# Placement of the gathered-row accumulators in scratch, and ordering of the indirect cell fetches on the Pool queue

A Trainium2 kernel in raw Bass, reviewed for correctness before it was run.

## The reference

~~~python
import jax, jax.numpy as jnp
from jax import lax
import numpy as np
D_MODEL = 1024
BATCH = 1
SEQ = 512
DEPTH = 2
CHUNK = 64
D_MIX = D_MODEL
D_CONV = D_MIX // 2
D_POOL = D_MIX - D_CONV
CONV_HEADS = 8
CONV_WIDTH = 31
POOL_WINDOWS = (2, 4, 8, 16)
N_POOL_GROUPS = len(POOL_WINDOWS)
POOL_GROUP = D_POOL // N_POOL_GROUPS
D_IN = 2 * D_CONV + D_POOL
PEER_HEADS = 8
N_KEYS = 128
N_EXPERTS = N_KEYS * N_KEYS
D_KEY = 256
D_HALF = D_KEY // 2
PEER_TOPK = 16
PEER_BLOCK = 128
EPS = 1e-6
kernel_name = "hybrid_conv_pool_peer_encoder"
def rmsnorm(x, g):
    xf = x.astype(jnp.float32)
    y = xf * lax.rsqrt(jnp.mean(xf * xf, axis=-1, keepdims=True) + EPS)
    return (y * g.astype(jnp.float32)).astype(x.dtype)
def modulate(h, shift, scale):
    return h * (1 + scale[:, None, :]) + shift[:, None, :]
def conv_mixer(z_val, z_gate, w_dw, b_dw, ln_g, ln_b):
    u = z_val * jax.nn.sigmoid(z_gate)
    y = lax.conv_general_dilated(
        u, w_dw[:, None, :], window_strides=(1,),
        padding=[(CONV_WIDTH - 1, 0)],
        dimension_numbers=("NWC", "WIO", "NWC"),
        feature_group_count=D_CONV) + b_dw
    yf = y.astype(jnp.float32)
    mu = jnp.mean(yf, axis=-1, keepdims=True)
    var = jnp.mean(jnp.square(yf - mu), axis=-1, keepdims=True)
    yn = (yf - mu) * lax.rsqrt(var + EPS) * ln_g.astype(jnp.float32) + ln_b.astype(jnp.float32)
    return jax.nn.silu(yn).astype(z_val.dtype)
def pool_mixer(z, w_grp, b_grp, scale):
    B, S, _ = z.shape
    zf = z.astype(jnp.float32)
    cs = jnp.cumsum(zf, axis=1)
    t1 = jnp.arange(1, S + 1, dtype=jnp.float32)[None, :, None]
    outs = []
    for g, w in enumerate(POOL_WINDOWS):
        sl = slice(g * POOL_GROUP, (g + 1) * POOL_GROUP)
        csg = cs[:, :, sl]
        lagged = jnp.pad(csg, ((0, 0), (w, 0), (0, 0)))[:, :S]
        cnt = jnp.minimum(t1, float(w))
        outs.append((csg - lagged) / cnt - zf[:, :, sl])
    p = jnp.concatenate(outs, axis=-1).astype(z.dtype).reshape(B, S, N_POOL_GROUPS, POOL_GROUP)
    y = jnp.einsum("bsgc,gcd->bsgd", p, w_grp) + b_grp
    return y.reshape(B, S, D_POOL) * scale
def peer(h, w_q, sub_keys, u_tab, v_tab):
    B, S, D = h.shape
    T = B * S
    hf = h.reshape(T, D)
    q = (hf @ w_q).reshape(T, PEER_HEADS, 2, D_HALF)
    s = jnp.einsum("thpd,hpkd->thpk", q, sub_keys).astype(jnp.float32)
    top_v, top_i = lax.top_k(s, PEER_TOPK)
    comb = (top_v[:, :, 0, :, None] + top_v[:, :, 1, None, :]).reshape(
        T, PEER_HEADS, PEER_TOPK * PEER_TOPK)
    best_v, best_j = lax.top_k(comb, PEER_TOPK)
    i1 = jnp.take_along_axis(top_i[:, :, 0], best_j // PEER_TOPK, axis=-1)
    i2 = jnp.take_along_axis(top_i[:, :, 1], best_j % PEER_TOPK, axis=-1)
    idx = (i1 * N_KEYS + i2).astype(jnp.int32)
    gate = jax.nn.softmax(best_v, axis=-1).astype(h.dtype)
    M = PEER_HEADS * PEER_TOPK
    nb = T // PEER_BLOCK
    xs = hf.reshape(nb, PEER_BLOCK, D)
    ids = idx.reshape(nb, PEER_BLOCK, M)
    gs = gate.reshape(nb, PEER_BLOCK, M)
    def block(args):
        xb, ib, gb = args
        a = jnp.einsum("tmd,td->tm", u_tab[ib], xb)
        wgt = gb * jax.nn.gelu(a, approximate=False)
        return jnp.einsum("tm,tmd->td", wgt, v_tab[ib])
    y = lax.map(block, (xs, ids, gs))
    return y.reshape(B, S, D)
def setup_inputs(seed: int = 0) -> dict:
    key = jax.random.key(seed)
    ks = jax.random.split(key, 24)
    f32 = jnp.float32
    D = D_MODEL
    def nrm(k, shape, scale):
        return jax.random.normal(k, shape, f32) * scale
    return {
        "x": nrm(ks[0], (BATCH, SEQ, D), 1.0),
        "c": nrm(ks[1], (BATCH, D), 1.0),
        "w_ada": nrm(ks[2], (DEPTH, D, 6 * D), 0.5 * D ** -0.5),
        "b_ada": nrm(ks[3], (DEPTH, 6 * D), 0.02),
        "norm1_g": 1.0 + nrm(ks[4], (DEPTH, D), 0.05),
        "norm2_g": 1.0 + nrm(ks[5], (DEPTH, D), 0.05),
        "w_in": nrm(ks[6], (DEPTH, D, D_IN), D ** -0.5),
        "w_out": nrm(ks[7], (DEPTH, D_MIX, D), D_MIX ** -0.5),
        "conv_w": nrm(ks[8], (DEPTH, CONV_WIDTH, D_CONV), CONV_WIDTH ** -0.5),
        "conv_b": nrm(ks[9], (DEPTH, D_CONV), 0.02),
        "conv_ln_g": 1.0 + nrm(ks[10], (DEPTH, D_CONV), 0.05),
        "conv_ln_b": nrm(ks[11], (DEPTH, D_CONV), 0.02),
        "pool_w": nrm(ks[12], (DEPTH, N_POOL_GROUPS, POOL_GROUP, POOL_GROUP), POOL_GROUP ** -0.5),
        "pool_b": nrm(ks[13], (DEPTH, N_POOL_GROUPS, POOL_GROUP), 0.02),
        "pool_scale": 1.0 + nrm(ks[14], (DEPTH, D_POOL), 0.1),
        "peer_wq": nrm(ks[15], (DEPTH, D, PEER_HEADS * D_KEY), D ** -0.5),
        "peer_keys": nrm(ks[16], (DEPTH, PEER_HEADS, 2, N_KEYS, D_HALF), D_HALF ** -0.5),
        "peer_u": nrm(ks[17], (DEPTH, N_EXPERTS, D), D ** -0.5),
        "peer_v": nrm(ks[18], (DEPTH, N_EXPERTS, D), (PEER_HEADS * PEER_TOPK) ** -0.5),
        "final_g": 1.0 + nrm(ks[19], (D,), 0.05),
    }
def reference(x, c, w_ada, b_ada, norm1_g, norm2_g, w_in, w_out, conv_w, conv_b,
              conv_ln_g, conv_ln_b, pool_w, pool_b, pool_scale, peer_wq, peer_keys,
              peer_u, peer_v, final_g):
    cond = jax.nn.silu(c)
    for l in range(DEPTH):
        mod = cond @ w_ada[l] + b_ada[l]
        sh1, sc1, g1, sh2, sc2, g2 = jnp.split(mod, 6, axis=-1)
        h = modulate(rmsnorm(x, norm1_g[l]), sh1, sc1)
        z = h @ w_in[l]
        ya = conv_mixer(z[..., :D_CONV], z[..., D_CONV:2 * D_CONV],
                        conv_w[l], conv_b[l], conv_ln_g[l], conv_ln_b[l])
        yb = pool_mixer(z[..., 2 * D_CONV:], pool_w[l], pool_b[l], pool_scale[l])
        mix = jnp.concatenate([ya, yb], axis=-1) @ w_out[l]
        x = x + g1[:, None, :] * mix
        h = modulate(rmsnorm(x, norm2_g[l]), sh2, sc2)
        x = x + g2[:, None, :] * peer(h, peer_wq[l], peer_keys[l], peer_u[l], peer_v[l])
    return rmsnorm(x, final_g)
_drawn_inputs = setup_inputs
def setup_inputs(seed=0):
    import zlib
    import numpy as np
    out = dict(_drawn_inputs(seed))
    spreads = {}
    factors = {'norm1_g': 3.355,
     'norm2_g': 8.0,
     'conv_b': 8.0,
     'conv_ln_g': 5.498,
     'conv_ln_b': 8.0,
     'pool_b': 8.0,
     'peer_wq': 2.858,
     'peer_keys': 2.828,
     'peer_u': 3.158,
     'peer_v': 2.842}
    for name, (base, spread) in spreads.items():
        noise = np.random.default_rng([zlib.crc32(name.encode()), seed]).standard_normal(out[name].shape)
        drawn = base * np.exp(spread * noise) if base else spread * noise
        out[name] = __import__('jax').numpy.asarray(drawn.astype(out[name].dtype))
    for name, factor in factors.items():
        out[name] = (out[name] * factor).astype(out[name].dtype)
    return out
~~~

## The kernel before

This version failed with a semaphore race:

~~~text
SemaphoreRace: DVE (I-10183) waits for semaphore $211 cells_landed0 >= 16, which can be met by Pool (I-5334) (incremented it to 16) and also by Pool (I-5414) (incremented it to 96): on hardware the wait may pass after either.
~~~

Parts that the change does not touch are left out, as marked.

~~~python
from contextlib import ExitStack
import concourse.bass as bass
from concourse import mybir
ALU = mybir.AluOpType
ACT = mybir.ActivationFunctionType
AX_X = mybir.AxisListType.X
F32 = mybir.dt.float32
F32R = mybir.dt.float32r
F16 = mybir.dt.float16
U32 = mybir.dt.uint32
I32 = mybir.dt.int32
P = 128
LOWEST = -3.4028234e38
GATE_UP = 16384.0
COL_NORM1, COL_NORM2, COL_BADA = 0, 8, 16
COL_CONVB, COL_LNG, COL_LNB, COL_POOLB, COL_POOLS, COL_CONVW = 64, 68, 72, 76, 80, 84
def hybrid_encoder(nc, x_in, c_in, ada_t, win_t, wout_t, wq_t, u_t, v_t, keys_in, poolw_in, small_in,
                   finalg_in, ident_in, out):
    DEPTH, N_ADA = ada_t.shape[0], ada_t.shape[1]
    D = ada_t.shape[3]
    KC = D // P
    LAST = DEPTH - 1
    T = x_in.shape[2]
    N_WIN, N_WOUT, N_WQ, N_U, N_V = (w.shape[1] for w in (win_t, wout_t, wq_t, u_t, v_t))
    CONV = N_WIN // 3
    TAPS = 31
    WINDOWS = (2, 4, 8, 16)
    HEADS, TOPK = N_WQ // 2, 16
    SEGS = 2 * HEADS
    TT = T // P
    EPS = 1e-6
    RING = 4
    SHARED = 4
    PE_TAPS = TAPS + SHARED
    OWN_LOW = N_WIN + 2
    SUM_LAG = 3
    TAPS_PER_LOW = 6
    GATED_AT = {18: 1, 32: 2, 48: 3}
    EARLY_LATER = 4
    LATER_SLOTS = 4
    UPAD, ZPAD = TAPS - 1, max(WINDOWS)
    stages, base = {}, 0
    for name, n in (("win", N_WIN), ("wout", N_WOUT), ("wq", N_WQ), ("u", N_U), ("v", N_V)):
        assert n % RING == 0
        stages[name] = base
        base += n
    CHUNKS = base
    ROUNDS = CHUNKS // RING
    NEXT_SLOTS = 8
    NEXT_FROM = 3
    NEXT_ROUNDS = (N_ADA - NEXT_SLOTS) // RING
    ADA_FIRST = 2 * KC
    LATER = N_ADA - ADA_FIRST
    ADA_EARLY = 2
    RETRIEVING = 14 * N_U // 32
    OWN = 96
    TD = T - OWN
    PICKS = HEADS * TOPK
    SPARE = P - OWN
    THIRDS = OWN // SPARE
    TURNS = PICKS - SPARE
    ROWS = 4
    TOK = 8
    GTOK = 64
    GBLOCKS = -(-TD // GTOK)
    TG = GBLOCKS * GTOK
    EARLY, LATE = RETRIEVING + 2 * RING, TG // TOK
    G_OF = [(GBLOCKS + 1) // 2, GBLOCKS // 2]
    ADD_FIRST = 6
    CELLS_AHEAD = 20
    PER_THIRD = TURNS // THIRDS // ROWS
    ADD_LAST = ADD_FIRST + TURNS // ROWS
    assert TURNS == THIRDS * SPARE and ROWS == RING and ADD_LAST < N_V // RING
    GCH = GTOK // TOK
    PER_BANK = 512 // P
    ga_dram = nc.dram_tensor("ga_scratch", [N_U, P, T], F32, kind="Internal").ap()
    g_dram = nc.dram_tensor("g_scratch", [GBLOCKS, P, N_U, GTOK], F32, kind="Internal").ap()
    ctx = ExitStack()
    with ctx:
        def sb(name, shape, dt=F32):
            return ctx.enter_context(nc.sbuf_tensor(name, shape, dt))
        def sem(name):
            return ctx.enter_context(nc.semaphore(name))
        x = sb("x", [P, KC, T])
        h = sb("h", [P, KC, T])
        h_hi = sb("h_hi", [P, KC, T], F32R)
        h_lo = sb("h_lo", [P, KC, T], F32R)
        ring = sb("ring", [P, RING, KC * P])
        w_hi = sb("w_hi", [P, 2, KC * P], F32R)
        w_lo = sb("w_lo", [P, 2, KC * P], F32R)
        v_hi = sb("v_hi", [P, 2, T], F32R)
        v_lo = sb("v_lo", [P, 2, T], F32R)
        norm_tmp = sb("norm_tmp", [P, 4, T])
        scratch = sb("scratch", [P, 32 * T])
        u_pad = sb("u_pad", [P, CONV, UPAD + T])
        z_pad = sb("z_pad", [P, CONV, ZPAD + T])
        keys = sb("keys", [P, SEGS * P])
        small = sb("small", [P, COL_CONVW + CONV * TAPS])
        ones = sb("ones", [P, P])
        ident = sb("ident", [P, P])
        iota_b = sb("iota_b", [P, P], F16)
        iota_f = sb("iota_f", [P, 16])
        inv_count = sb("inv_count", [P, 16])
        cond = sb("cond", [P, D])
        finalg = sb("finalg", [P, KC])
        mod_sum = sb("mod_sum", [P, N_ADA])
        mod = sb("mod", [P, N_ADA])
        coef = sb("coef", [P, 2, KC])
        row_base = sb("row_base", [P, 1])
        own_token = sb("own_token", [P, 1])
        def part(at, n):
            return scratch[:, at * T:(at + n) * T]
        mix = part(0, 8).rearrange("p (c t) -> p c t", t=T)
        sq = part(8, 8).rearrange("p (c t) -> p c t", t=T)
        conv_y = part(16, 4).rearrange("p (c t) -> p c t", t=T)
        pooled = part(20, 4).rearrange("p (c t) -> p c t", t=T)
        psum_a = part(24, 3)[:, 0:2 * (ZPAD + T)].rearrange("p (c t) -> p c t", t=ZPAD + T)
        conv_odd = part(27, 1)
        diag = norm_tmp[:, 0, :].rearrange("p (a t) -> p a t", t=P)
        sig = part(28, 2).rearrange("p (c t) -> p c t", t=T)
        poolw = part(30, 1).rearrange("p (g d) -> p g d", d=P)
        iota_i = part(31, 1)[:, 0:P].bitcast(I32)
        def tap(i):
            return part(8 + i // TT, 1)[:, i % TT * P:(i % TT + 1) * P] if i < TAPS else \
                part(31, 1)[:, (i - TAPS) * P:(i - TAPS + 1) * P]
        ada = part(16, 8).rearrange("p (s c) -> p s c", c=D)
        q_t = part(0, 16).rearrange("p (n t) -> p n t", t=T)
        ada_next = part(0, 2 * NEXT_SLOTS).rearrange("p (s c) -> p s c", c=D)
        scores = part(16, 16).rearrange("p (a s k) -> p a s k", a=TT, s=SEGS)
        g_out = part(0, 32).rearrange("p (b i t) -> p b i t", b=2, t=GTOK)
        ga_in = part(0, RING)[:, 0:RING * TG].rearrange("p (s t) -> p s t", t=TG)
        g_in = part(RING, RING)[:, 0:RING * TG].rearrange("p (s b t) -> p s b t", s=2, b=GBLOCKS)
        own_y = [part(26 + 2 * n, 2) for n in range(THIRDS)]
        folds = [part(22, 1)[:, n * OWN:(n + 1) * OWN] for n in range(THIRDS)]
        v_rows = v_t.rearrange("l e p d -> (l e p) d")
        ga_cells = ga_dram.rearrange("e p t -> (e p t)").unsqueeze(1)
        u_flat, z_flat = (t[:, :, :].rearrange("p c t -> p (c t)") for t in (u_pad, z_pad))
        own_rows = [u_flat[:, 0:D], u_flat[:, D:2 * D], z_flat[:, 0:D], part(24, 2)]
        picked = [z_flat[:, D + n * PICKS:D + (n + 1) * PICKS] for n in range(3)]
        i1_t, i2_t, ghi_t, glo_t = (keys[:, n * T:n * T + TG] for n in range(4))
        keys_v = keys[:, :].rearrange("p (s k) -> p s k", k=P)
        hf = h[:, :, :].rearrange("p c t -> p (c t)")
        i1_f, i2_f, gate = (hf[:, n * T:(n + 1) * T].rearrange("p (a m) -> p a m", a=TT) for n in range(3))
        rest = hf[:, 3 * T:8 * T]
        own_i, own_e, own_g, own_w = (rest[:, 1792 + n * TURNS:1792 + (n + 1) * TURNS] for n in range(4))
        vals = rest[:, 0:256].rearrange("p (s k) -> p s k", k=TOPK)
        idx_u = rest[:, 256:512].bitcast(U32).rearrange("p (s k) -> p s k", k=TOPK)
        idx_f = rest[:, 512:768].rearrange("p (s k) -> p s k", k=TOPK)
        best = rest[:, 768:896].rearrange("p (s k) -> p s k", k=TOPK)
        bj = rest[:, 896:1024].bitcast(U32)
        ja_u = rest[:, 1024:1152].bitcast(U32)
        jb_u = rest[:, 1152:1280].bitcast(U32)
        ja_f = rest[:, 1280:1408].rearrange("p (s k) -> p s k", k=TOPK)
        jb_f = rest[:, 1408:1536].rearrange("p (s k) -> p s k", k=TOPK)
        gsum = rest[:, 1536:1536 + TT * HEADS]
        ginv = rest[:, 1600:1600 + TT * HEADS]
        big = u_pad[:, :, :].rearrange("p c t -> p (c t)")[:, 0:SEGS * P]
        big2 = z_pad[:, :, :].rearrange("p c t -> p (c t)")[:, 0:SEGS * P]
        def later(n):
            s = n % LATER_SLOTS
            if EARLY_LATER <= n < 3 * KC:
                return hf[:, s * D:(s + 1) * D]
            return part((0 if n < EARLY_LATER else 16) + 2 * s, 2)
        hb = hf.bitcast(F16)
        hot2 = hb[:, 0:2 * TOK * P].rearrange("p (b j i) -> p b j i", b=2, j=TOK)
        hot1 = hb[:, 2 * TOK * P:6 * TOK * P].rearrange("p (b j q i) -> p b j q i", b=2, j=TOK, q=2)
        bank = ctx.enter_context(nc.psum_tensor("bank", [P, 8, 512], F32))
        tile_landed = [sem(f"tile_landed{s}") for s in range(RING)]
        tile_used = [sem(f"tile_used{s}") for s in range(RING)]
        x_landed, const_landed, cond_landed = sem("x_landed"), sem("const_landed"), sem("cond_landed")
        small_landed, poolw_landed, keys_landed = sem("small_landed"), sem("poolw_landed"), sem("keys_landed")
        consts_made, cond_ready = sem("consts_made"), sem("cond_ready")
        x_new = sem("x_new")
        squared, summed, var_ready, root_ready = sem("squared"), sem("summed"), sem("var_ready"), sem("root_ready")
        diag_ready, spread, down_done = sem("diag_ready"), sem("spread"), sem("down_done")
        scaled, h_ready = sem("scaled"), sem("h_ready")
        dve_step, act_step, pool_step = sem("dve_step"), sem("act_step"), sem("pool_step")
        coef_ready = sem("coef_ready")
        ada_landed = [sem(f"ada_landed{s}") for s in range(RING)]
        ada_used = [sem(f"ada_used{s}") for s in range(RING)]
        next_landed = [sem(f"next_landed{s}") for s in range(NEXT_SLOTS)]
        next_used = [sem(f"next_used{s}") for s in range(NEXT_SLOTS)]
        later_landed = [sem(f"later_landed{s}") for s in range(LATER_SLOTS)]
        later_used = [sem(f"later_used{s}") for s in range(LATER_SLOTS)]
        sig_ready, u_ready, z_ready = sem("sig_ready"), sem("u_ready"), sem("z_ready")
        pads_zeroed, pooled_ready, pool_product = sem("pads_zeroed"), sem("pooled_ready"), sem("pool_product")
        conv_ready, centered, ln_squared, normed = sem("conv_ready"), sem("centered"), sem("ln_squared"), sem("normed")
        ln_summed = sem("ln_summed")
        taps_made, conv_last, conv_part, last_ready = sem("taps_made"), sem("conv_last"), sem("conv_part"), sem("last_ready")
        mix_a_ready, mix_b_ready = sem("mix_a_ready"), sem("mix_b_ready")
        hi_ready_h, lo_ready_h = sem("hi_ready_h"), sem("lo_ready_h")
        q_ready, score_product, score_ready = sem("q_ready"), sem("score_product"), sem("score_ready")
        split_hi, chunk_done, gelu_done = sem("split_hi"), sem("chunk_done"), sem("gelu_done")
        ga_stored = [sem(f"ga_stored{s}") for s in range(RING)]
        retrieved, exp_done, gate_ready = sem("retrieved"), sem("exp_done"), sem("gate_ready")
        turned = sem("turned")
        hot_ready, gate_product, gate_copied = sem("hot_ready"), sem("gate_product"), sem("gate_copied")
        g_stored = [sem(f"g_stored{b}") for b in range(2)]
        ga_landed = [sem(f"ga_landed{s}") for s in range(RING)]
        g_landed = [sem(f"g_landed{s}") for s in range(2)]
        w_step, v_high, w_ready = sem("w_step"), sem("v_high"), sem("w_ready")
        own_ready, own_spread = sem("own_ready"), sem("own_spread")
        cells_landed = [sem(f"cells_landed{n}") for n in range(ROWS)]
        rows_landed = [sem(f"rows_landed{n}") for n in range(ROWS)]
        rows_used, own_done = sem("rows_used"), sem("own_done")
        own_weighed, folds_made = sem("own_weighed"), sem("folds_made")
        out_ready, out_stored = sem("out_ready"), sem("out_stored")
        ROOTS = 3
        def wait_landed(eng, l, first, n):
            eng.wait_ge(tile_landed[n % RING], 16 * ROUNDS * l + 16 * first + 16 * (n // RING) + 16)
        def wait_hi(eng, l, first, n):
            eng.wait_ge(split_hi, CHUNKS * l + RING * first + (n + 1))
        def wait_lo(eng, l, first, n):
            eng.wait_ge(tile_used[n % RING], ROUNDS * l + first + (n // RING) + 2)
        def wait_product(eng, l, first, n):
            eng.wait_ge(chunk_done, CHUNKS * l + RING * first + (n + 3))
        def settle(eng):
            eng.nop(nofuse=True)
        block = ctx.enter_context(nc.Block())
        @block.sync
        def _(sp):
            sp.dma_start(x[:, :, :], x_in).then_inc(x_landed, 16)
            sp.dma_start(cond[:, :], c_in.to_broadcast([P, D])).then_inc(cond_landed, 16)
            sp.dma_start(finalg[:, :], finalg_in).then_inc(const_landed, 16)
            sp.dma_start(ident[:, :], ident_in).then_inc(const_landed, 16)
            with sp.Fori(0, ADA_FIRST // RING) as r:
                for s in range(RING):
                    sp.wait_ge(ada_used[s], r + 1)
                    sp.dma_start(ada[:, s, :], ada_t[0, RING * r + s]).then_inc(ada_landed[s], 16)
            def load_tile(l, src, i, first, n):
                sp.wait_ge(tile_used[n % RING], ROUNDS * l + first + (n // RING + 1))
                sp.dma_start(ring[:, n % RING, :], src[l, i]).then_inc(tile_landed[n % RING], 16)
            def load_later(n):
                sp.wait_ge(later_used[n % LATER_SLOTS], n // LATER_SLOTS + 1)
                sp.dma_start(later(n), ada_t[0, ADA_FIRST + n]).then_inc(later_landed[n % LATER_SLOTS], 16)
            with sp.Fori(0, DEPTH) as l:
                for n in range(6):
                    load_tile(l, win_t, n, 0, stages["win"] + n)
                with sp.If(l < 1):
                    for n in range(EARLY_LATER):
                        load_later(n)
                for n in range(6, N_WIN):
                    load_tile(l, win_t, n, 0, stages["win"] + n)
                for n in range(RING):
                    load_tile(l, wout_t, n, 0, stages["wout"] + n)
                with sp.If(l < 1):
                    sp.wait_ge(lo_ready_h, KC)
                    for n in range(EARLY_LATER, KC):
# ... lines 249 to 319 left out
        def _(pe):
# ... lines 321 to 355 left out
            IN_ORDER = list(range(KC))
# ... lines 357 to 397 left out
            with pe.Fori(0, DEPTH) as l:
# ... lines 399 to 518 left out
                for k in range(KC):
                    for w_part, v_part in ((w_hi, v_hi), (w_hi, v_lo), (w_lo, v_hi)):
                        pe.matmul(bank[:, k, 0:TD], w_part[:, b, k * P:(k + 1) * P], v_part[:, b, 0:TD],
                                  start=False, stop=(w_part is w_lo))
                    for n in range(THIRDS):
                        mm = pe.matmul(bank[:, k, TD:T], own_y[n][:, k * P:(k + 1) * P], folds[n],
                                       start=(n == 0), stop=(n == THIRDS - 1))
                    mm.then_inc(down_done, 1)
                    if k >= SUM_LAG:
# ... lines 528 to 533 left out
        def _(act):
# ... lines 535 to 552 left out
            with act.Fori(0, DEPTH) as l:
# ... lines 554 to 620 left out
                    copy(q_t[:, n, :], bank[:, 2 + n % 6, :]).then_inc(q_ready, 1)
                for s in range(LATER_SLOTS):
                    act.wait_ge(later_used[s], LATER // LATER_SLOTS + 1)
                for a in range(TT):
                    for b in range(4):
                        act.wait_ge(score_product, 4 * TT * l + (4 * a + b + 1))
                        copy(scores[:, a, 4 * b:4 * b + 4, :],
                             bank[:, 4 * (a % 2) + b, :].rearrange("p (s k) -> p s k", k=P)).then_inc(score_ready, 1)
                def gelu(r, s):
                    act.wait_ge(ga_stored[s], 16 * (N_U // RING) * l + 16 * r + 16)
                    act.activation(norm_tmp[:, s, :], bank[:, s % 2, :], ACT.Gelu).then_inc(gelu_done, 1)
                    act.wait_ge(gelu_done, N_U * l + RING * r + (s + 3))
                    act.dma_start(ga_dram[RING * r + s], norm_tmp[:, s, :]).then_inc(ga_stored[s], 16)
                act.preload_act_table(ACT.Gelu)
                with act.Fori(0, RETRIEVING // RING) as r:
                    for s in range(RING):
                        hi(r, stages["u"] + s + 2)
                        gelu(r, s)
                act.wait_ge(retrieved, TT * l + TT)
                act.activation(gate[:, :, :], gate[:, :, :], ACT.Exp).then_inc(exp_done, 1)
                act.preload_act_table(ACT.Gelu)
                for r in range(RETRIEVING // RING, EARLY // RING):
                    for s in range(RING):
                        hi(r, stages["u"] + s + 2)
                        gelu(r, s)
                act.wait_ge(own_ready, l + 1)
                for own, of in zip((own_i, own_e, own_g), picked):
                    act.dma_start(own[0:OWN, :], of[SPARE:P, 0:TURNS]).then_inc(own_spread, 16)
                    for n in range(THIRDS):
                        act.dma_start(own[OWN:P, n * SPARE:(n + 1) * SPARE], of[SPARE + n:P:THIRDS, TURNS:PICKS])\
                           .then_inc(own_spread, 16)
                def gate_block(pair, b):
                    for n in range(GCH):
                        r = 2 * GCH // RING * pair + (EARLY + GCH * b + n) // RING
                        s = (GCH * b + n) % RING
                        hi(r, stages["u"] + s + 2)
                        gelu(r, s)
                        act.wait_ge(gate_product, LATE * l + 2 * GCH * pair + (GCH * b + n + 3))
                        if n == 0:
                            act.wait_ge(g_stored[b], 16 * G_OF[b] * l + 16 * pair + 16)
                        for half in range(TOK // PER_BANK):
                            t0 = n * TOK + half * PER_BANK
                            ins = act.activation(g_out[:, b, :, t0:t0 + PER_BANK],
                                                 bank[:, 2 + 2 * (s % 2) + half, :].rearrange("p (t i) -> p i t", i=P),
                                                 ACT.Copy, scale=1.0 / GATE_UP)
                        ins.then_inc(gate_copied, 1)
                    act.wait_ge(gate_copied, LATE * l + 2 * GCH * pair + (GCH * b + GCH + 2))
                    act.dma_start(g_dram[2 * pair + b], g_out[:, b, :, :]).then_inc(g_stored[b], 16)
                with act.Fori(0, GBLOCKS // 2) as pair:
                    for b in range(2):
                        gate_block(pair, b)
                gate_block(GBLOCKS // 2, 0)
                with act.Fori((EARLY + LATE) // RING, N_U // RING - 1) as r:
                    for s in range(RING):
                        hi(r, stages["u"] + s + 2)
                        gelu(r, s)
                def split_v(r, n):
                    b = n % 2
                    act.wait_ge(w_step, N_V * l + RING * r + (n + 1))
                    wait_product(act, l, r, stages["v"] + n - 2)
                    copy(v_hi[:, b, 0:TD], ga_in[:, n % RING, 0:TD]).then_inc(v_high, 1)
                for s in range(RING):
                    if s >= 2:
                        act.wait_ge(w_step, N_V * l + (s - 1))
                        copy(v_hi[:, s - 2, 0:TD], ga_in[:, s - 2, 0:TD]).then_inc(v_high, 1)
                    hi(N_U // RING - 1, stages["u"] + s + 2)
                    gelu(N_U // RING - 1, s)
                def high_rounds(start, end):
                    with act.Fori(start, end) as r:
                        for s in range(RING):
                            split_v(r, s + 2)
                            hi(r, stages["v"] + s + 2)
                high_rounds(0, N_V // RING - 1)
                for s in range(RING - 2):
                    split_v(N_V // RING - 1, s + 2)
                    hi(N_V // RING - 1, stages["v"] + s + 2)
            for k in range(KC):
                square(2 * DEPTH, k)
            root(ROOTS * DEPTH)
        @block.gpsimd
        def _(pool):
            pool.memset(ones[:, :], 1.0).then_inc(consts_made, 1)
            pool.iota(iota_i, [[1, P]], base=0, channel_multiplier=0).then_inc(pool_step, 1)
            pool.wait_ge(pool_step, 1)
            pool.tensor_copy(iota_f[:, :], iota_i[:, 0:16]).then_inc(pool_step, 1)
            pool.tensor_copy(iota_b[:, :], iota_i).then_inc(consts_made, 1)
            pool.memset(row_base[:, :], 0.0).then_inc(consts_made, 1)
            pool.wait_ge(consts_made, 3)
            pool.iota(iota_i[:, 0:1], [[1, 1]], base=T - P, channel_multiplier=1).then_inc(pool_step, 1)
            pool.wait_ge(pool_step, 3)
            pool.tensor_copy(own_token[:, :], iota_i[:, 0:1]).then_inc(consts_made, 1)
            SPREADS = 16 * 3 * (1 + THIRDS)
            for l in range(DEPTH):
                pool.wait_ge(x_new, 2 * KC * l + KC)
                pool.memset(u_pad[:, :, 0:UPAD], 0.0)
                pool.memset(z_pad[:, :, 0:ZPAD], 0.0)
                pool.memset(psum_a[:, :, 0:ZPAD], 0.0).then_inc(pads_zeroed, 1)
                pool.wait_ge(pads_zeroed, l + 1)
                def lo(first, n):
                    wait_hi(pool, l, first, n)
                    pool.tensor_tensor(w_lo[:, n % 2, :], ring[:, n % RING, :], w_hi[:, n % 2, :].bitcast(F32),
                                       ALU.subtract).then_inc(tile_used[n % RING], 1)
                for n in range(OWN_LOW, N_WIN + RING):
                    lo(0, n)
                with pool.Fori(N_WIN // RING + 1, (stages["u"] + EARLY) // RING) as r:
                    for s in range(RING):
                        lo(r, s)
                pool.wait_ge(own_spread, SPREADS * l + SPREADS)
                def fetch_rows(n):
                    pool.wait_ge(rows_used, TURNS * l + n + 1)
                    pool.indirect_dma_start(own_rows[n % ROWS], None, v_rows,
                                            bass.IndirectOffsetOnAxis(ap=own_i[:, n:n + 1].bitcast(U32), axis=0))\
                        .then_inc(rows_landed[n % ROWS], 16)
                def fetch_cells(n):
                    pool.wait_ge(w_ready, N_V * l + n + 2 + RING)
                    pool.indirect_dma_start(own_w[:, n:n + 1], None, ga_cells,
                                            bass.IndirectOffsetOnAxis(ap=own_e[:, n:n + 1].bitcast(U32), axis=0))\
                        .then_inc(cells_landed[n % ROWS], 16)
                for s in range(RING):
                    pool.wait_ge(ga_stored[s], 16 * (N_U // RING) * l + 16 * (N_U // RING) + 16)
                for n in range(CELLS_AHEAD):
                    fetch_cells(n)
                for n in range(TURNS):
                    if n + CELLS_AHEAD < TURNS:
                        fetch_cells(n + CELLS_AHEAD)
                    fetch_rows(n)
        @block.vector
        def _(dve):
            steps = [0]
            POOL_STEPS = sum(w.bit_length() - 1 + 2 for w in WINDOWS)
            STEPS = 3 * 5 + 4 + (CONV - 1) * TAPS - SHARED + 1 + POOL_STEPS + TT * (5 * (SEGS + HEADS) + 12) + 14
            for s in range(RING):
                dve.nop().then_inc(ada_used[s], 1)
            for s in range(LATER_SLOTS):
                dve.nop().then_inc(later_used[s], 1)
            for s in range(NEXT_SLOTS):
                dve.nop().then_inc(next_used[s], 1)
            dve.nop().then_inc(w_ready, RING)
            dve.nop().then_inc(rows_used, ROWS)
            dve.wait_ge(consts_made, 4)
            dve.tensor_scalar(inv_count[:, :], iota_f[:, :], 1.0, None, ALU.add).then_inc(dve_step, 1)
            dve.wait_ge(dve_step, 1)
            dve.reciprocal(inv_count[:, :], inv_count[:, :]).then_inc(dve_step, 1)
            dve.wait_ge(dve_step, 2)
            dve.wait_ge(const_landed, 32)
            dve.wait_ge(x_landed, 16)
            dve.nop().then_inc(x_new, KC)
            FIRST = 2
            def modulate_later(n):
                dve.wait_ge(later_landed[n % LATER_SLOTS], 16 * (n // LATER_SLOTS) + 16)
                dve.scalar_tensor_tensor(later(n), later(n), 1.0, cond[:, :], ALU.mult, ALU.mult,
                                         accum_out=mod_sum[:, ADA_FIRST + n:ADA_FIRST + n + 1])\
                   .then_inc(later_used[n % LATER_SLOTS], 1)
            def wait_later(n):
                for s in range(LATER_SLOTS):
                    dve.wait_ge(later_used[s], n // LATER_SLOTS + 1)
            def modulate(s, m):
                dve.scalar_tensor_tensor(ada[:, s, :], ada[:, s, :], 1.0, cond[:, :], ALU.mult, ALU.mult,
                                         accum_out=mod_sum[:, bass.ds(m, 1)]).then_inc(ada_used[s], 1)
            def first_modulation(start, end):
                with dve.Fori(start, end) as r:
                    for s in range(RING):
                        dve.wait_ge(ada_landed[s], 16 * r + 16)
                        modulate(s, RING * r + s)
            dve.wait_ge(cond_ready, 1)
            first_modulation(0, ADA_EARLY)
            def count(ins):
                steps[0] += 1
                ins.then_inc(dve_step, 1)
            def rstd(l, n_root, width):
                v, r0, r, t = (norm_tmp[:, 1, n * TT:(n + 1) * TT] for n in range(4))
                def link(ins):
                    count(ins)
                    dve.wait_ge(dve_step, STEPS * l + (FIRST + steps[0]))
                for a in range(TT):
                    cols = slice(a * P, (a + 1) * P)
                    ins = dve.scalar_tensor_tensor(norm_tmp[:, 2, cols], bank[:, 0, cols], 1.0 / width, ident[:, :],
                                                   ALU.mult, ALU.mult, accum_out=t[:, a:a + 1])
                link(ins)
                dve.tensor_scalar(v, t, EPS, None, ALU.add).then_inc(var_ready, 1)
                dve.wait_ge(root_ready, n_root + 1)
                link(dve.reciprocal(r, r0))
                link(dve.tensor_tensor(t, r, r, ALU.mult))
                link(dve.scalar_tensor_tensor(t, t, -0.5, v, ALU.mult, ALU.mult))
                link(dve.scalar_tensor_tensor(r, t, 1.5, r, ALU.add, ALU.mult))
                dve.tensor_tensor(diag, ident[:, :].unsqueeze(1).to_broadcast([P, TT, P]),
                                  r.unsqueeze(2).to_broadcast([P, TT, P]), ALU.mult).then_inc(diag_ready, 1)
            def roots(n_root):
                dve.wait_ge(spread, n_root + 1)
                return bank[:, 1, :]
            def norm_roots(l, n_norm, n_root):
                dve.wait_ge(summed, n_norm + 1)
                rstd(l, n_root, D)
            def scale(n_root, coefs, done):
                r = roots(n_root)
                for k in range(KC):
                    dve.scalar_tensor_tensor(h[:, k, :], x[:, k, :], coefs[:, k:k + 1], r, ALU.mult, ALU.mult)\
                       .then_inc(done, 1)
            with dve.Fori(0, DEPTH) as l:
                def link(ins):
                    count(ins)
                    dve.wait_ge(dve_step, STEPS * l + (FIRST + steps[0]))
                def lo_h(n_norm, n, col):
                    for k in range(KC):
                        dve.wait_ge(hi_ready_h, 3 * KC * l + (n + k + 1))
                        dve.scalar_tensor_tensor(h_lo[:, k, :], h[:, k, :], mod[:, col + k:col + k + 1],
                                                 h_hi[:, k, :].bitcast(F32), ALU.add, ALU.subtract).then_inc(lo_ready_h, 1)
                norm_roots(l, 2 * l, ROOTS * l)
                settle(dve)
                with dve.If(l < 1):
                    first_modulation(ADA_EARLY, ADA_FIRST // RING)
                dve.wait_ge(small_landed, 16 * l + 16)
                for s in range(RING):
                    dve.wait_ge(ada_used[s], ADA_FIRST // RING + 1)
                for s in range(NEXT_SLOTS):
                    dve.wait_ge(next_used[s], N_ADA // NEXT_SLOTS * l + 1)
                def add_bias(first, n):
                    link(dve.tensor_tensor(mod[:, first:first + n], mod_sum[:, first:first + n],
                                           small[:, COL_BADA + first:COL_BADA + first + n], ALU.add))
                def gains(which, col, gain):
                    dve.scalar_tensor_tensor(coef[:, which, :], mod[:, col:col + KC], 1.0, small[:, gain:gain + KC],
                                             ALU.add, ALU.mult).then_inc(coef_ready, 1)
                    dve.wait_ge(coef_ready, 2 * l + (which + 1))
                add_bias(0, ADA_FIRST)
                gains(0, KC, COL_NORM1)
                def lo(n):
                    wait_hi(dve, l, 0, n)
                    dve.tensor_tensor(w_lo[:, n % 2, :], ring[:, n % RING, :], w_hi[:, n % 2, :].bitcast(F32),
                                      ALU.subtract).then_inc(tile_used[n % RING], 1)
                def some_later(start, end):
                    with dve.If(l < 1):
# ... lines 852 to 1061 left out
                WEIGHED = THIRDS + TURNS // ROWS
                OF_SLOT = TURNS // ROWS
                def weigh(n):
                    for s in range(ROWS):
                        dve.wait_ge(cells_landed[s], 16 * OF_SLOT * l + 16 * n + 16)
                    cols = bass.ds(ROWS * n, ROWS)
                    dve.tensor_tensor(own_w[:, cols], own_w[:, cols], own_g[:, cols], ALU.mult).then_inc(own_weighed, 1)
                def add(n, s, to):
                    dve.wait_ge(rows_landed[s], 16 * OF_SLOT * l + 16 * n + 16)
                    dve.wait_ge(own_weighed, WEIGHED * l + n + (THIRDS + 1))
                    dve.wait_ge(rows_used, TURNS * l + ROWS * n + (ROWS + s))
                    dve.scalar_tensor_tensor(to, own_rows[s], own_w[:, bass.ds(ROWS * n + s, 1)], to,
                                             ALU.mult, ALU.add).then_inc(rows_used, 1)
                with dve.Fori((EARLY + LATE) // RING, N_U // RING) as r:
# ... lines 1076 to 1079 left out
                for b in range(2):
                    dve.wait_ge(g_stored[b], 16 * G_OF[b] * l + 16 * G_OF[b] + 16)
                for to in own_y:
                    dve.memset(to, 0.0).then_inc(own_weighed, 1)
                for n, to in enumerate(folds):
                    for i in range(THIRDS):
                        every_third = slice(i, OWN, THIRDS)
                        if i == n:
                            ins = dve.tensor_tensor(to[:, every_third], ident[:, every_third], ident[:, OWN:P], ALU.add)
# ... lines 1089 to 1122 left out
                rounds(0, ADD_FIRST, None)
                for n, to in enumerate(own_y):
                    rounds(ADD_FIRST + n * PER_THIRD, ADD_FIRST + (n + 1) * PER_THIRD, late_add(to))
                dve.wait_ge(rows_used, TURNS * l + TURNS + ROWS)
                dve.nop().then_inc(own_done, 1)
                rounds(ADD_LAST, N_V // RING - 1, None)
# ... lines 1129 to 1138 left out
def kernel(**inputs):
# ... lines 1140 to 1142 left out
    L = inputs["w_ada"].shape[0]
    D = inputs["w_ada"].shape[1]
    KC = D // P
# ... lines 1146 to 1175 left out
    for name, v in arrays.items():
        arrays[name] = v = np.ascontiguousarray(v)
        args[name] = nc.dram_tensor(name, v.shape, mybir.dt.from_np(v.dtype), kind="ExternalInput").ap()
    seq = a["x"].shape[1]
    out = nc.dram_tensor("out", [P, KC, seq], F32, kind="ExternalOutput").ap()
# ... lines 1181 to 1184 left out
~~~

## The change

The last 96 tokens are handled by indirect gathers on Pool: activation cells go into `own_w`, value rows go into `own_rows`, and DVE accumulates into three `own_y` buffers that PE folds at the end of the layer. The change issues each cell fetch only after the previous fetch of the same semaphore slot has landed, so a count on `cells_landed` identifies one set of landed cells. It also places the three accumulators at scratch parts 20, 26 and 28, leaving parts 30 and 31 to the pool weights and the extra taps. Fetching 20 turns ahead is kept.

~~~diff
--- before.py
+++ after.py
@@ -129,9 +129,9 @@
         scores = part(16, 16).rearrange("p (a s k) -> p a s k", a=TT, s=SEGS)
         g_out = part(0, 32).rearrange("p (b i t) -> p b i t", b=2, t=GTOK)
         ga_in = part(0, RING)[:, 0:RING * TG].rearrange("p (s t) -> p s t", t=TG)
         g_in = part(RING, RING)[:, 0:RING * TG].rearrange("p (s b t) -> p s b t", s=2, b=GBLOCKS)
-        own_y = [part(26 + 2 * n, 2) for n in range(THIRDS)]
+        own_y = [part(n, 2) for n in (20, 26, 28)]
         folds = [part(22, 1)[:, n * OWN:(n + 1) * OWN] for n in range(THIRDS)]
         v_rows = v_t.rearrange("l e p d -> (l e p) d")
         ga_cells = ga_dram.rearrange("e p t -> (e p t)").unsqueeze(1)
         u_flat, z_flat = (t[:, :, :].rearrange("p c t -> p (c t)") for t in (u_pad, z_pad))
@@ -732,8 +732,10 @@
                                             bass.IndirectOffsetOnAxis(ap=own_i[:, n:n + 1].bitcast(U32), axis=0))\
                         .then_inc(rows_landed[n % ROWS], 16)
                 def fetch_cells(n):
                     pool.wait_ge(w_ready, N_V * l + n + 2 + RING)
+                    if n >= ROWS:
+                        pool.wait_ge(cells_landed[n % ROWS], 16 * TURNS // ROWS * l + 16 * (n // ROWS))
                     pool.indirect_dma_start(own_w[:, n:n + 1], None, ga_cells,
                                             bass.IndirectOffsetOnAxis(ap=own_e[:, n:n + 1].bitcast(U32), axis=0))\
                         .then_inc(cells_landed[n % ROWS], 16)
                 for s in range(RING):
~~~

## The check

The check is the build for the chip, then a run in the instruction-level simulator with its race detector on. The run must end, and the outputs must be finite and agree with the reference within bounds. The ways it can end:

A. it passes
B. a data race: two accesses to the same memory (SBUF, PSUM or DRAM) that nothing orders, a PSUM bank conflict among them
C. a semaphore race: a wait that different increments can meet, or an increment or clear that is not ordered with a wait and can change what the wait sees
D. deadlock or hang: instructions wait on each other for ever, whether the build finds the cycle, the simulator stops, or the run times out
E. NaN or inf turns up in an output or on the way
F. wrong values: finite, but they differ from the reference by more than the check allows
G. a read of memory that was never written or still holds another tile's data, or an access out of bounds
H. the build refuses the kernel: no space, an operand or instruction that the hardware rules do not allow, or a check of the builder such as low-precision accumulation
I. the chip stops the program with an error

## The review, before the run

**Cell semaphores (the old failure).** `TURNS` is 128 - 32 = 96 and `ROWS` is 4, so each slot takes 24 increments of 16 per layer.
- Before the change, fetches 0, 4, 8, 12, 16 and 20 all added to `cells_landed[0]` with nothing ordering their completions. Those totals are 16 to 96, the two ends named in the report. The Trainium skill page "DMA: Bandwidth & Descriptors" says DMAs on one queue do not complete in order, so a count of 16 did not prove that fetch 0 had landed.
- The new wait is `16 * TURNS // ROWS * l + 16 * (n // ROWS)`. Python evaluates this as 384·l + 16·(n//4).
- Fetch 4 waits for 16, fetch 20 for 80 and fetch 92 for 368. In layer 1, fetch 4 waits for 400. Each value is the total after fetch n-4, neither one short nor one over.
- Increments within a slot now form a chain. `weigh(n)` waits on every slot for 384·l + 16n + 16, and any later increment has the needed one in its past.

**First fetches of layer 1.** For n < 4 there is no explicit wait on the slot. DVE's last `weigh` in layer 0 waited for 384 on all slots. Pool then passes `pool.wait_ge(x_new, 2 * KC * l + KC)` and a `w_ready` count of layer 1, both of which follow that `weigh`. The chain holds across layers.

**Deadlock.** The new wait depends only on a DMA that Pool has already issued.
- `fetch_rows(4m+3)` follows `fetch_cells(4m+23)`, which needs 4m+25 weight steps of this layer.
- Round 6+m starts after 24+4m steps, so one step of that round must precede its last add. The round body is not shown, but this requirement is unchanged.
- Adds 0 to 2 of the round need only 4m+22 to 4m+24 steps.

**Row ring.** `rows_used` starts at 4, and `fetch_rows(n)` needs 96·l + n + 1, so the fourth row after an add waits for that add. `rows_landed` therefore never has two increments in flight in a slot.

**`own_w`.** Each fetch writes one column. `weigh(n)` multiplies columns 4n to 4n+3 after all four slots have landed. Fetches ahead touch other columns. `own_weighed` gives 3 memsets + 24 weighs = 27 = `WEIGHED`, and `add` waits for n + 4, which is correct.

**New place of `own_y`.** The buffers are now parts 20–21, 26–27 and 28–29, each 1024 words wide, which equals `D`. `folds` is part 22 (288 of 512 words) and `own_rows[3]` is parts 24–25, so there is no overlap.
- In the value stage, `ga_in` and `g_in` use parts 0–7 and `sq` uses parts 8–15.
- Earlier contents are `g_out`, block 1. DVE waits for both `g_stored` totals before `dve.memset(to, 0.0)`.
- `scores`, `ada` and the `later` slots in parts 16–23 are finished before that.
- In the next layer, `pooled`, `psum_a`, `conv_odd` and `sig` reuse these parts. Pool's memset of `psum_a` waits for every `x_new` of the old layer. The others follow that layer's products.
- Parts 30–31 are no longer held by an accumulator, so an early `poolw` load cannot hit one.

**`own_rows[3]` against `g_out`.** Pool has no wait on `g_stored`, but `fetch_cells(0)` needs two weight steps of this layer, and DVE's `g_stored` waits come before the value rounds.

**Values and PSUM.** Fold n adds spare partition 96+j to token n+3j, matching the strided spread DMAs. All 128 partitions of the index arrays are written. The fold group starts after the main group in the same bank has stopped; clearing the written bits leaves that data in place.

**Least trust.** The earlier run stopped at the first `weigh`, so the remaining adds, the fold and layer 1 lack that evidence. The hidden rounds and SP's loads for the next layer are the most doubtful part. No shown line breaks there.

A 74%, B 8%, C 6%, D 4%, E 1%, F 4%, G 1%, H 1%, I 1%.

Forecast: A

## The result

The version passed the check. It also gave the right result on a Trainium2 chip.

## Why

**The cell semaphores.** Before the change, fetches 0, 4, 8, 12, 16 and 20 all incremented `cells_landed[0]`, and Pool did not wait for any of them to land. The sixth increment brings the total to 96. The earlier report names that value beside 16: the wait for 16 could be met by either.

The Trainium skill ("DMA: Bandwidth & Descriptors") explains the danger. A DMA issued from Pool raises its semaphore once for each of the 16 engines, and the engines finish independently. A later DMA's early engines can therefore fill an earlier DMA's count.

The new line is `pool.wait_ge(cells_landed[n % ROWS], 16 * TURNS // ROWS * l + 16 * (n // ROWS))`. With `TURNS` 96 and `ROWS` 4 it waits for 384·l + 16·(n//4), the total once fetch n-4 has landed. Fetch 4 waits for 16, fetch 20 for 80, and fetch 4 of layer 1 for 400. At most one fetch per slot is then in flight, so any count at or above `weigh(n)`'s 384·l + 16n + 16 has the needed landing in its past.

Small slips that would break this (not run):
- One more 16 in the value would make Pool wait for the DMA issued just behind the wait, which is a hang.
- One less 16 could leave two fetches in flight on a slot.
- Without the `l` term, every such wait in layer 1 would already be met, and the race would return there.

**The first four fetches of a layer.** They skip the new wait. In layer 1 they are covered because `weigh(23)` of layer 0 waits for 384 on all four slots. Pool then needs `pool.wait_ge(x_new, 2 * KC * l + KC)` and a `w_ready` count of the new layer.

**No new cycle.** The added wait depends only on a DMA that Pool issued earlier. Issue order and the `w_ready` thresholds are as before. `fetch_rows(4m+3)` still follows `fetch_cells(4m+23)`, which needs 4m+25 weight steps of the layer.

**The accumulators.** `own_y = [part(n, 2) for n in (20, 26, 28)]` occupies parts 20–21, 26–27 and 28–29. `folds` lies in part 22 and `own_rows[3]` in parts 24–25. A start of 21 would have put an accumulator over `folds` (not run).

All three lie in block 1 of `g_out`, which covers parts 16–31. The store of that block must finish first: DVE waits for both `g_stored` totals before `dve.memset(to, 0.0)`. Parts 30 and 31, which hold `poolw`, the extra taps and `iota_i`, are no longer covered by an accumulator.

**Rows and weights.** `rows_used` starts at 4 and `fetch_rows(n)` waits for 96·l + n + 1, so a row buffer is refilled only after its add. `own_weighed` rises by 3 + 24 = 27 a layer, which is `WEIGHED`.

**What is not settled.** The earlier report concerns only the cell semaphore. No run shows either part of the change alone, so the first run does not show that the accumulators had to move. The cost of the shorter queue of cell fetches was not measured.

## On a chip

A simulator pass does not by itself show the order in which the 16 DMA engines complete on silicon; the Trainium skill ("DMA: Bandwidth & Descriptors") says that they finish independently. The version did give the right result on a Trainium2 chip, but one such result does not cover every timing, and for that the argument rests on the waits in the code.

## The review in hindsight

The forecast was right. The step that decided it was the arithmetic on the new wait: "Each value is the total after fetch n-4, neither one short nor one over." It was carried into layer 1 with the value 400, and the four fetches that skip the wait were closed separately through the last `weigh` of layer 0. The overlap check of parts 20–21, 26–27 and 28–29 against `folds`, `own_rows[3]` and `g_out` covered the other half of the change.

One sentence rests on the earlier report: "The earlier run stopped at the first `weigh`". The report names a wait for 16 on slot 0, which fits `weigh(0)` of layer 0. The caution drawn from it, that the later adds and layer 1 had no evidence yet, was sound.

## What to carry to other kernels

When several DMAs in flight share one semaphore, a count below their full total does not say which of them has landed. Unless the wait is for their full total, either give each one in flight its own semaphore, or make the issuer wait for the slot's previous total, directly or through an engine that has waited for it, before it issues the next. Check that total at the first reuse, at the last trip, and in the second pass of the outer loop, and close separately any trips that skip the wait. When a buffer moves within a shared scratch, list every other view of its new range, the wait that ends each earlier use and the wait that holds back each later one.
